# Last two blocks' closing gate stage reordered: middle block's gate deferred through DRAM, last block's gate moved to the seven-product scheme, row broadcast by transpose

A Trainium2 kernel in Tile, reviewed for correctness before it was run.

## The reference

~~~python
import jax, jax.numpy as jnp
from jax import lax
import numpy as np
D_MODEL = 1024
BATCH = 1
SEQ = 2048
DEPTH = 1
DEC_BATCH = 1
DEC_SEQ = 64
PAST_LEN = 512
CHUNK = 64
D_PLE = 256
D_A = 1024
CONV_W = 3
H_B = 8
K_B = 128
V_B = 128
D_B = H_B * V_B
SPLIT_SIZES = (D_A, D_A, D_A, D_A, H_B * K_B, H_B * K_B, D_B, D_B, D_MODEL, D_MODEL)
N_IN = 4 * D_A + 2 * H_B * K_B + 2 * D_B + 2 * D_MODEL
EPS = 1e-6
QK_SCALE = K_B ** -0.5
kernel_name = 'hybrid_shortconv_hgrn2_stream_step'
def rms_norm(x, g):
    xf = x.astype(jnp.float32)
    y = xf * lax.rsqrt(jnp.mean(xf * xf, axis=-1, keepdims=True) + EPS) * g.astype(jnp.float32)
    return y.astype(x.dtype)
def split_cols(z):
    out, off = [], 0
    for s in SPLIT_SIZES:
        out.append(z[..., off:off + s])
        off += s
    return out
def causal_conv3(u_ext, w):
    T = u_ext.shape[1] - (CONV_W - 1)
    out = w[0] * u_ext[:, 0:T]
    for j in range(1, CONV_W):
        out = out + w[j] * u_ext[:, j:j + T]
    return out
def hgrn2_block(S, q, k, v, logf):
    L = q.shape[1]
    b = jnp.cumsum(logf, axis=1)
    ref = b[:, (L - 1) // 2][:, None]
    qe = q * jnp.exp(b - ref)
    ke = k * jnp.exp(ref - b)
    causal = jnp.tril(jnp.ones((L, L), dtype=bool))
    att = jnp.where(causal, jnp.einsum('bthk,bshk->bhts', qe, ke), 0.0)
    o = jnp.einsum('bhts,bshv->bthv', att, v) + jnp.einsum('bthk,bhkv->bthv', q * jnp.exp(b), S)
    b_last = b[:, -1]
    S_new = jnp.exp(b_last)[..., None] * S + jnp.einsum('bshk,bshv->bhkv', k * jnp.exp(b_last[:, None] - b), v)
    return S_new, o
def hgrn2_scan(S0, q, k, v, logf):
    B, T = q.shape[0], q.shape[1]
    if T <= CHUNK:
        return hgrn2_block(S0, q, k, v, logf)
    n = T // CHUNK
    def to_chunks(a):
        return jnp.moveaxis(a.reshape((B, n, CHUNK) + a.shape[2:]), 1, 0)
    def step(S, xs):
        return hgrn2_block(S, xs[0], xs[1], xs[2], xs[3])
    S_fin, o = lax.scan(step, S0, (to_chunks(q), to_chunks(k), to_chunks(v), to_chunks(logf)))
    o = jnp.moveaxis(o, 0, 1).reshape(B, T, H_B, V_B)
    return S_fin, o
def encoder_layer(x, p, conv_hist, S0, lb, w_in, conv_w, g_pre, g_onorm, w_a_out, w_b_out, w_o,
                  g_post, g_ple, w_ple_gate, w_ple_proj):
    B, T = x.shape[0], x.shape[1]
    h = rms_norm(x, g_pre)
    proj = jnp.einsum('btd,dn->btn', h, w_in)
    vA, bA, cA, zA, q, f, iv, zB, gA, gB = split_cols(proj)
    u = cA * vA
    u_ext = jnp.concatenate([conv_hist.astype(u.dtype), u], axis=1)
    conv = causal_conv3(u_ext, conv_w)
    yA = jnp.einsum('btc,cd->btd', jax.nn.silu(zA) * bA * conv, w_a_out)
    new_conv = u_ext[:, -(CONV_W - 1):]
    fg = lb + (1.0 - lb) * jax.nn.sigmoid(f.astype(jnp.float32))
    logf = jnp.log(fg).reshape(B, T, H_B, K_B)
    kk = (1.0 - fg).reshape(B, T, H_B, K_B)
    qq = (jax.nn.silu(q.astype(jnp.float32)) * QK_SCALE).reshape(B, T, H_B, K_B)
    vv = iv.astype(jnp.float32).reshape(B, T, H_B, V_B)
    S_new, o = hgrn2_scan(S0.astype(jnp.float32), qq, kk, vv, logf)
    o = o * lax.rsqrt(jnp.mean(o * o, axis=-1, keepdims=True) + EPS)
    o = (o.reshape(B, T, D_B) * g_onorm.astype(jnp.float32)).astype(x.dtype)
    yB = jnp.einsum('btc,cd->btd', o * jax.nn.silu(zB), w_b_out)
    merged = jax.nn.sigmoid(gA) * yA + jax.nn.sigmoid(gB) * yB
    out = jnp.einsum('btd,de->bte', merged, w_o)
    x = x + rms_norm(out, g_post)
    gate = jax.nn.sigmoid(jnp.einsum('btd,de->bte', rms_norm(x, g_ple), w_ple_gate))
    x = x + jnp.einsum('btp,pd->btd', p.astype(x.dtype), w_ple_proj) * gate
    return x, new_conv, S_new
def setup_inputs(seed: int = 0) -> dict:
    key = jax.random.key(seed)
    ks = jax.random.split(key, 20)
    nrm = jax.random.normal
    f32 = jnp.float32
    return {
        'x_prompt': nrm(ks[0], (BATCH, SEQ, D_MODEL), f32),
        'x_sample': nrm(ks[1], (DEC_BATCH, DEC_SEQ, D_MODEL), f32),
        'state_conv': nrm(ks[2], (DEPTH, DEC_BATCH, CONV_W - 1, D_A), f32),
        'state_hgrn': 0.5 * nrm(ks[3], (DEPTH, DEC_BATCH, H_B, K_B, V_B), f32),
        'p_prompt': nrm(ks[4], (DEPTH, BATCH, SEQ, D_PLE), f32),
        'p_sample': nrm(ks[5], (DEPTH, DEC_BATCH, DEC_SEQ, D_PLE), f32),
        'w_in': nrm(ks[6], (DEPTH, D_MODEL, N_IN), f32) * D_MODEL ** -0.5,
        'conv_w': nrm(ks[7], (DEPTH, CONV_W, D_A), f32) * CONV_W ** -0.5,
        'lb_raw': 0.1 * nrm(ks[8], (DEPTH + 1, H_B * K_B), f32),
        'g_pre': 1.0 + 0.05 * nrm(ks[9], (DEPTH, D_MODEL), f32),
        'g_onorm': 1.0 + 0.05 * nrm(ks[10], (DEPTH, D_B), f32),
        'w_a_out': nrm(ks[11], (DEPTH, D_A, D_MODEL), f32) * D_A ** -0.5,
        'w_b_out': nrm(ks[12], (DEPTH, D_B, D_MODEL), f32) * D_B ** -0.5,
        'w_o': nrm(ks[13], (DEPTH, D_MODEL, D_MODEL), f32) * D_MODEL ** -0.5,
        'g_post': 1.0 + 0.05 * nrm(ks[14], (DEPTH, D_MODEL), f32),
        'g_ple': 1.0 + 0.05 * nrm(ks[15], (DEPTH, D_MODEL), f32),
        'w_ple_gate': nrm(ks[16], (DEPTH, D_MODEL, D_MODEL), f32) * D_MODEL ** -0.5,
        'w_ple_proj': nrm(ks[17], (DEPTH, D_PLE, D_MODEL), f32) * D_PLE ** -0.5,
    }
def reference(x_prompt, x_sample, state_conv, state_hgrn, p_prompt, p_sample, w_in, conv_w, lb_raw,
              g_pre, g_onorm, w_a_out, w_b_out, w_o, g_post, g_ple, w_ple_gate, w_ple_proj):
    lbs = jnp.cumsum(jax.nn.softmax(lb_raw.astype(jnp.float32), axis=0), axis=0)
    xp, xs = x_prompt, x_sample
    conv_p, hgrn_p, conv_s, hgrn_s = [], [], [], []
    for i in range(DEPTH):
        layer_w = (w_in[i], conv_w[i], g_pre[i], g_onorm[i], w_a_out[i], w_b_out[i], w_o[i],
                   g_post[i], g_ple[i], w_ple_gate[i], w_ple_proj[i])
        zero_conv = jnp.zeros((xp.shape[0], CONV_W - 1, D_A), xp.dtype)
        zero_S = jnp.zeros((xp.shape[0], H_B, K_B, V_B), jnp.float32)
        xp, cp, sp = encoder_layer(xp, p_prompt[i], zero_conv, zero_S, lbs[i], *layer_w)
        xs, cs, ss = encoder_layer(xs, p_sample[i], state_conv[i], state_hgrn[i], lbs[i], *layer_w)
        conv_p.append(cp)
        hgrn_p.append(sp)
        conv_s.append(cs)
        hgrn_s.append(ss)
    new_conv_prompt = jnp.stack(conv_p)
    new_hgrn_prompt = jnp.stack(hgrn_p)
    new_conv_sample = jnp.stack(conv_s)
    new_hgrn_sample = jnp.stack(hgrn_s)
    return (xp, xs, new_conv_prompt, new_hgrn_prompt, new_conv_sample, new_hgrn_sample)
_drawn_inputs = setup_inputs
def setup_inputs(seed=0):
    import zlib
    import numpy as np
    out = dict(_drawn_inputs(seed))
    spreads = {}
    factors = {'g_ple': 8.0}
    for name, (base, spread) in spreads.items():
        noise = np.random.default_rng([zlib.crc32(name.encode()), seed]).standard_normal(out[name].shape)
        drawn = base * np.exp(spread * noise) if base else spread * noise
        out[name] = __import__('jax').numpy.asarray(drawn.astype(out[name].dtype))
    for name, factor in factors.items():
        out[name] = (out[name] * factor).astype(out[name].dtype)
    return out
~~~

## The kernel before

This version passed the check below.

Parts that the change does not touch are left out, as marked.

~~~python
from contextlib import ExitStack, nullcontext
from functools import partial
from itertools import zip_longest
import concourse.bass as bass
import concourse.tile as tile
from concourse import mybir
from concourse.masks import make_identity
from concourse._compat import with_exitstack
F32 = mybir.dt.float32
F32R = mybir.dt.float32r
I32 = mybir.dt.int32
AF = mybir.ActivationFunctionType
ALU = mybir.AluOpType
PSUM = bass.MemoryType.PSUM
DRAM = bass.MemoryType.DRAM
P = 128
D = 1024
KB = D // P
KH = KB // 2
NH = 8
CH = 64
SEQ = 2048
DEC = 64
TOK = SEQ + DEC
PLE = 256
EPS = 1e-6
QK_SCALE = 128 ** -0.5
VA, BA, CA, ZA, QQ, FF, IV, ZB, GA, GB = range(10)
W_A, W_B, W_O, W_G = 80, 88, 96, 104
CUT = 1344
BN = 704
HN = BN // 2
NB = TOK // BN
RING = 52
HALVES = 9
LEAD = 7
# ... lines 37 to 52 left out
PRODUCTS = (
# ... lines 54 to 61 left out
IN_TURN = (("A11", "B11"), ("A12", "B21"), ("S2", "T2"), ("S3", "T3"), ("A22", "T4"), ("S1", "T1"), ("S4", "B22"))
# ... lines 63 to 79 left out
):
    nc = tc.nc
    V, A, G, T, SP = nc.vector, nc.scalar, nc.gpsimd, nc.tensor, nc.sync
    blocks = plan()
    NPART = max(len(b["parts"]) for b in blocks)
    const = ctx.enter_context(tc.tile_pool(name="const", bufs=1))
    wp = ctx.enter_context(tc.tile_pool(name="wp", bufs=4))
    ring = ctx.enter_context(tc.tile_pool(name="ring", bufs=RING))
    small = ctx.enter_context(tc.tile_pool(name="small", bufs=4))
    dram = ctx.enter_context(tc.tile_pool(name="dram", bufs=1, space=DRAM))
    psg = ctx.enter_context(tc.tile_pool(name="psg", bufs=5, space=PSUM))
    psa = ctx.enter_context(tc.tile_pool(name="psa", bufs=3, space=PSUM))
# ... lines 92 to 95 left out
    def rt(n=BN, dt=F32):
        t = ring.tile([P, BN + 4], dt, tag="r", name=nm("r"))
        return t if n is None else t[:, :n]
    def hf(n=HN):
        return ring.tile([P, HN + 32], F32, tag="hf", name=nm("hf"), bufs=HALVES)[:, :n]
    def ps_attn():
        return psa.tile([P, 512], F32, tag="pa", name=nm("pa"))
    def ps_gemm():
        return psg.tile([P, 512], F32, tag="pg", name=nm("pg"))[:, :HN]
    def spill(kind, j):
        return dram.tile([P, BN], F32, tag=f"{kind}{j}", name=nm(kind), bufs=2)
    ident = const.tile([P, P], F32, tag="ident", name="ident")
    make_identity(nc, ident)
    ones = const.tile([P, 1], F32, tag="ones", name="ones")
    V.memset(ones, 1.0)
    mhalf = const.tile([P, 1], F32, tag="mhalf", name="mhalf")
    V.memset(mhalf, -0.5)
    vec = const.tile([P, 9, KB], F32, tag="vec", name="vec")
    g_pre, g_on, g_post, g_ple = (vec[:, i, :] for i in range(4))
    cw = [vec[:, 4 + i, :] for i in range(3)]
    caus = const.tile([P, P], I32, tag="caus", name="caus")
    keep = const.tile([P, BN], F32, tag="keep", name="keep")
    atts = [
        const.tile([P, max(len(b["parts"][i]) for b in blocks), P], F32, tag=f"att{i}", name=f"att{i}") for i in range(NPART)
    ]
    lbt = const.tile([P, 4, KB], F32, tag="lbt", name="lbt")
    lb, omlb, nomlb, tmp = (lbt[:, i, :] for i in range(4))
    lb0, lb1 = vec[:, 7, :], vec[:, 8, :]
    hist_p = const.tile([P, KB, 2], F32, tag="histp", name="hist_p")
    V.memset(hist_p, 0.0)
    hist_s = const.tile([P, KB, 2], F32, tag="hists", name="hist_s")
    states = [None] * NH
    lone = [const.tile([P, 1, P], F32, tag=f"lone{i}", name=f"lone{i}") for i in range(3)]
    def constants():
# ... lines 130 to 148 left out
        V.tensor_scalar(nomlb, lb, 1.0, -1.0, ALU.mult, ALU.add)
    def split(src, hi, lo):
        return A.copy(hi, src).ins, V.tensor_tensor(lo, src, hi.bitcast(F32), ALU.subtract).ins
    def split_rt(src):
        hi, lo = rt(dt=F32R), rt(dt=F32R)
        split(src, hi, lo)
        return hi, lo
    def load_raw(src):
        raw = wp.tile([P, 4, P], F32, tag="raw", name=nm("raw"), bufs=5)
# ... lines 158 to 160 left out
    def low_tile():
# ... lines 162 to 164 left out
        return wp.tile([P, 4, P], F32R, tag="lo", name=nm("lo"))
    def sum_tile(dt=F32):
        return wp.tile([P, 4, P], dt, tag="s", name=nm("s"), bufs=3)
    def split_w(raw, key=None):
        hi = wp.tile([P, 4, P], F32R, tag="hi", name=nm("hi"))
# ... lines 170 to 174 left out
        lo = wp.tile([P, 4, P], F32R, tag="lo", name=nm("lo"))
        split(raw, hi, lo)
        if key is not None:
            lows[key] = dram.tile([P, 4, P], F32, tag=f"lo{key}", name=nm("low"), bufs=1)
            SP.dma_start(lows[key], lo.bitcast(F32))
        return hi, lo
    def load_w(idx, anew=False):
        parts = []
        for half_ in range(2):
# ... lines 184 to 190 left out
    def paced(dma):
        tc.add_manual_dep(
# ... lines 193 to 199 left out
    def hook():
        if hooks:
            step = hooks.pop(0)
            if step is not None:
                step()
    def run(gen, n=None):
        for i, _ in enumerate(gen):
            if n is not None and i + 1 == n:
                break
    sums = {}
    def keep_sum(name, i1, s):
        sums.setdefault(i1, {})[name] = dram.tile([P, 4, P], F32, tag=f"{name}_{i1}", name=nm(name), bufs=1)
        SP.dma_start(sums[i1][name], s)
        return split_w(s, (i1, name))
    def kept_w(i1, i2, name, anew=False):
        keys = dict(A11=(i1, 0), A12=(i1, 1), A22=(i2, 1))
        if name in keys:
            return split_w(load_raw(w_blk[keys[name]]), None if anew else keys[name])
        return split_w(load_raw(sums[i1][name]), (i1, name))
    def combined(i1, i2, first):
        with tc.high_priority():
            if not first:
# ... lines 222 to 236 left out
    def prepare_sums(firsts, ahead):
        groups = [(idx + g, idx + KH + g) for idx in firsts for g in range(KH)]
        def tile_of(dt=F32):
            return rt(4 * P, dt).rearrange("p (k c) -> p k c", c=P)
        def load(i1, i2):
# ... lines 242 to 245 left out
        def keep(name, i1, s):
            sums.setdefault(i1, {})[name] = dram.tile([P, 4, P], F32, tag=f"{name}_{i1}", name=nm(name), bufs=1)
            lows[i1, name] = dram.tile([P, 4, P], F32, tag=f"lo{name}_{i1}", name=nm("low"), bufs=1)
# ... lines 249 to 254 left out
        for n, (i1, _) in enumerate(groups):
# ... lines 256 to 268 left out
            yield
    def sgroup(i1, i2, hc, sink, first, mid=None, by_k=False):
        w = combined(i1, i2, first or i1 not in sums)
        ps, got = {}, {}
# ... lines 273 to 309 left out
    def half(t, h):
        return t[:, h * HN : (h + 1) * HN]
    def whole(x, y):
        if y is None:
            return x
# ... lines 315 to 317 left out
    def into(dst, x, y):
        if y is None:
            A.copy(dst, x)
        else:
            V.tensor_tensor(dst, x, y, ALU.add)
    def plain_group(i1, i2, hs, sink, raws=None, between=None):
        w, ps = {}, {}
        def split_of(c, h):
# ... lines 326 to 350 left out
        for c in range(2):
# ... lines 352 to 354 left out
            for h in range(2):
                sink(c, h, ps[c, h], None)
    def narrow(src):
        one = rt(dt=F32R)
        split(src, half(one, 0), half(one, 1))
        return half(one, 0), half(one, 1)
    def operand_of(raw, name, k):
        (b11, b12), (b21, b22) = ([half(raw[i], h) for h in range(2)] for i in (k, k + KH))
        if name == "T2":
# ... lines 364 to 369 left out
        return narrow(dict(B11=b11, B21=b21, T3=b12, T4=b21, T1=b11, B22=b22)[name])
    def in_turn(stages, operand):
        todo = [(st, n) for st in stages for n in range(7)]
        made = {0: operand}
# ... lines 374 to 377 left out
        for i, (st, n) in enumerate(todo):
# ... lines 379 to 381 left out
            for g in range(KH):
# ... lines 383 to 389 left out
                add = partial(T.matmul, ps, skip_group_check=not start)
                for k in range(KH):
                    xhi, xlo = xs[k]
                    add(hi[:, k, :], xhi, start=start and k == 0, stop=False)
                    add(hi[:, k, :], xlo, start=False, stop=False)
                    last[0] = add(lo[:, k, :], xhi, start=False, stop=k == KH - 1).ins
                if n == 0:
                    st["mid"].append(rt())
# ... lines 398 to 400 left out
                if n == 1:
                    st["sink"](g, 0, 0, ps, None)
                elif n == 2:
                    V.tensor_tensor(u2, u2, ps, ALU.add)
                elif n == 3:
                    with tc.high_priority():
                        A.copy(p7, ps)
                elif n == 4:
                    st["sink"](g, 1, 0, u2, ps)
                elif n == 5:
                    p5 = hf()
                    with tc.high_priority():
                        A.copy(p5, ps)
                    V.tensor_tensor(p7, p7, p5, ALU.add)
                    st["sink"](g, 1, 1, u2, p7)
                elif n == 6:
                    st["sink"](g, 0, 1, u2, ps)
                prepare(i + 1, g)
                hook()
            yield st["idx"], n
    def mm3(ps, w, act, k, c, ks=range(KB)):
        hi, lo = w[k // 4]
        xhi, xlo = act[k]
        T.matmul(ps, hi[:, k % 4, :], xhi[:, c], start=k == ks[0], stop=False)
        T.matmul(ps, hi[:, k % 4, :], xlo[:, c], start=False, stop=False)
        last[0] = T.matmul(ps, lo[:, k % 4, :], xhi[:, c], start=False, stop=k == ks[-1]).ins
    def cols_of(s):
        return slice(s["off"], s["off"] + s["n"])
    def gemm(idx, act, segs, anew=False):
        w = load_w(idx, anew)
        outs = []
        for s in segs:
# ... lines 433 to 438 left out
    def gemm_late(idxs, act, segs, late):
        ws = [load_w(i) for i in idxs]
        pss = [[ps_gemm() for _ in segs] for _ in idxs]
        ks = [k for k in range(KB) if k != late] + [late]
        for part in (ks[:-1], ks[-1:]):
            with placed() if len(part) == 1 else nullcontext():
                for row, w in zip(pss, ws):
                    for ps, s in zip(row, segs):
                        for k in part:
                            mm3(ps, w, act, k, cols_of(s), ks)
        return pss
    def gemm_by_k(idxs, act, segs, anew=False):
        ws = [load_w(i, anew) for i in idxs]
        pss = [[ps_gemm() for _ in segs] for _ in idxs]
        for k in range(KB):
            for row, w in zip(pss, ws):
                for ps, s in zip(row, segs):
                    mm3(ps, w, act, k, cols_of(s))
            if k % 2:
                hook()
        return pss
    def gemms(idx0, act, segs, by_k=False, late=KB - 1):
        j0, j1 = 0, KB
        if len(segs) > 1:
            yield from gemm_late([idx0, idx0 + 1], act, segs, late)
            j0 = 2
        if by_k:
            j1 -= 2
        for j in range(j0, j1):
            yield gemm(idx0 + j, act, segs)
        if by_k:
            yield from gemm_by_k([idx0 + j for j in range(j1, KB)], act, segs)
    def tiles_of(n):
        return [(i, min(i * P, n - P)) for i in range((n + P - 1) // P)]
    def rstd_of(ms_ap, out_ap, scale, start=0):
        scaled = V.tensor_scalar(out_ap, ms_ap, scale, EPS, ALU.mult, ALU.add).ins
        shape = [out_ap.shape[0], out_ap.shape[1]]
        G.tensor_tensor(out_ap, out_ap, mhalf[start : start + shape[0], :].to_broadcast(shape), ALU.pow)
        return scaled
    def cols_tile(n):
        return small.tile([P, (n + P - 1) // P], F32, tag=f"cols{n}", name=nm("cols"))
    def spread(cols, n):
        pb = ps_attn()
        with placed():
            for i, o in tiles_of(n):
                T.matmul(pb[:, o : o + P], cols[:, i : i + 1].to_broadcast([P, P]), ident, start=True, stop=True)
        return pb[:, :n]
    def spread_all(cols):
        rs = rt()
        for h in range(2):
            A.copy(half(rs, h), spread(cols[h], HN))
        return rs
    def col_rstd(acc, n):
        pc = ps_attn()
        cols = cols_tile(n)
        with placed():
            for i, o in tiles_of(n):
                T.matmul(pc[:, i : i + 1], acc[:, o : o + P], ones, start=True, stop=True)
        rstd_of(pc[:, : cols.shape[1]], cols, 1.0 / D)
        return cols
    def rms(acc, out, segs, copy=A.copy):
        cols = [col_rstd(acc[:, cols_of(sg)], sg["n"]) for sg in segs]
        yield
        for sg, col in zip(segs, cols):
            copy(out[:, cols_of(sg)], spread(col, sg["n"]))
        yield
    def sum_squares(j, src, acc, n):
        if j == 0:
            A.activation(acc, src, AF.Square)
        else:
            sq = rt(n)
            A.activation(sq, src, AF.Square)
            V.tensor_tensor(acc, acc, sq, ALU.add)
    def load_x(bl, k):
        t = rt()
        G.dma_start(t, x_fm[k * P : (k + 1) * P, bl["t0"] : bl["t0"] + BN])
        return t
    def row_rstd(bl, out):
        out.extend(cols_tile(HN) for _ in bl["segs"])
        todo = [(cols, s["t0"] + o, i) for cols, s in zip(out, bl["segs"]) for i, o in tiles_of(HN)]
        nxt = []
        for n in range(0, len(todo) + 2, 2):
            now, nxt = nxt, []
            for cols, o, i in todo[n : n + 2]:
                xts = [rt(512), rt(512)]
                for q, xt in enumerate(xts):
                    G.dma_start(xt, x_tok[o : o + P, q * 512 : q * 512 + 512])
                nxt.append((cols, i, xts))
            for cols, i, xts in now:
                sc = small.tile([P, 2], F32, tag="ss2", name=nm("ss2"))
                with behind_all(copies):
                    for q, xt in enumerate(xts):
                        A.activation(xt, xt, AF.Square, accum_out=sc[:, q : q + 1])
                V.tensor_tensor(sc[:, 0:1], sc[:, 0:1], sc[:, 1:2], ALU.add)
                rstd_of(sc[:, 0:1], cols[:, i : i + 1], 1.0 / D)
            yield
    def sums_of(hc, pair):
        (b11, b12), (b21, b22) = ([half(x, h) for h in range(2)] for x in pair)
# ... lines 537 to 540 left out
        V.tensor_tensor(half(t, 1), b21, half(t, 0), ALU.subtract)
        hi, lo = split_rt(s)
        hc["T3"].append((half(hi, 1), half(lo, 1)))
        hc["T1"].append((half(hi, 0), half(lo, 0)))
        hi, lo = rt(dt=F32R), rt(dt=F32R)
        done = split(t, hi, lo)
        hc["T2"].append((half(hi, 0), half(lo, 0)))
        hc["T4"].append((half(hi, 1), half(lo, 1)))
# ... lines 549 to 551 left out
    def operands(hc, rs, load):
        for i in range(KH):
            pair = []
            for k in (i, i + KH):
                pair.append(load(k))
                scaled_x(pair[-1], k, rs)
            hc["B11"].append(narrow(half(pair[0], 0)))
            sums_of(hc, pair)
            hi, lo = split_rt(pair[1])
            hc["B21"].append((half(hi, 0), half(lo, 0)))
            hc["B22"].append((half(hi, 1), half(lo, 1)))
            yield
    summed = []
    def first_operands(hc, rs, xs, hs):
        ends = []
        for k in range(KB):
            with behind_all(ends[k - 2][1:] if k >= 2 else ()):
                scaled_x(xs[k], k, rs)
            if k < KH:
                tiles = [rt(dt=F32R) for _ in range(2)]
                ends.append([split(half(xs[k], h), half(tiles[h], 0), half(tiles[h], 1)) for h in range(2)][-1])
                hs.append([(half(one, 0), half(one, 1)) for one in tiles])
            else:
                hi, lo = rt(dt=F32R), rt(dt=F32R)
                ends.append(split(xs[k], hi, lo))
                hs.append([(half(hi, h), half(lo, h)) for h in range(2)])
                hc["B11"].append(hs[k - KH][0])
# ... lines 579 to 584 left out
    def gate_sink(outs):
        def sink(c, h, x, y):
            if c == 0:
                A.activation(half(outs[0], h), whole(x, y), AF.Sigmoid)
# ... lines 589 to 595 left out
    def keep_gates(kept, kind, j, outs):
        for q, t in enumerate(outs):
            kept[kind, j + q] = spill(f"g{kind}_", j + q)
            G.dma_start(kept[kind, j + q], t)
    def gates(bl, hc, kept, first):
        groups = [(kind, j) for kind in (GA, GB) for j in range(0, KB, 2)]
        for kind, j in groups[: -1 if first else None]:
# ... lines 603 to 605 left out
            yield
    def path_a(bl, hc, a, first, extra, ready=None):
        for j in range(KB):
            next(extra, None)
# ... lines 610 to 655 left out
    def head_prep(bl, hc, hd, first, hs):
# ... lines 657 to 676 left out
        qc = small.tile([P, 2, BN // CH], F32, tag="qc", name=nm("qc"))
# ... lines 678 to 710 left out
    def head_attn(ip, gs, d, hd):
# ... lines 712 to 717 left out
        def tile3(i=None):
            if single and i is not None:
                return lone[i]
            if nt == 1:
                return small.tile([P, 1, P], F32, tag="one", name=nm("one"), bufs=5)
            return cols3(rt(nt * P), nt)
        def cols(t, g):
            end = g["off"] + ln
            return t[:, end - P : end]
# ... lines 727 to 754 left out
        if sample:
            cur = small.tile([P, P], F32, tag="s0", name=nm("s0"), bufs=1)
# ... lines 757 to 769 left out
        if g["end"]:
            end = small.tile([P, P], F32, tag="state", name=nm("state"), bufs=NH + 1)
# ... lines 772 to 789 left out
        ms = small.tile([P, 4], F32, tag="ms", name=nm("ms"))
# ... lines 791 to 802 left out
        yield
    def path_b(bl, hc, first, kept, fills, hs):
        def keep_z(hd, z):
            kept["o", hd] = spill("o", hd)
            G.dma_start(kept["o", hd], z)
        for hd in range(NH):
# ... lines 809 to 817 left out
            hooks.append(partial(keep_z, hd, d["z"]))
    def load_p(bl, queue):
        raws = [rt(), rt()]
        for k, raw in enumerate(raws):
            queue.dma_start(raw, p_fm[k * P : (k + 1) * P, bl["t0"] : bl["t0"] + BN])
        return raws
    def ple(bl, ph, kept, held=None, shared=False):
        for j in range(KB):
            if held is not None:
                hi, lo = held[j]
            else:
                raw = wp.tile([P, 4, P], F32, tag="raw", name=nm("raw"), bufs=5)[:, :2, :]
                SP.dma_start(raw, w_ple[j])
                with tc.high_priority():
                    hi = wp.tile([P, 4, P], F32R, tag="hi", name=nm("hi"))[:, :2, :]
# ... lines 833 to 849 left out
            else:
                kept["p", j] = spill("p", j)
                G.dma_start(kept["p", j], t)
                if not shared:
                    lows["p", j] = dram.tile([P, 2, P], F32, tag=f"lop{j}", name=nm("low"), bufs=1)
                    SP.dma_start(lows["p", j], lo.bitcast(F32))
            with behind_all((copied,) if hooks else ()):
                hook()
            yield
    def reload(d, pace=False):
        t = rt()
        dma = G.dma_start(t, d)
        if pace:
            paced(dma)
        return t
    def merge(bl, a, kept, extra):
        segs = bl["segs"]
        ob, m, mg, loaded = [], [], [], {}
        def fetch(kind, j):
            if j < KB:
                loaded[kind, j] = reload(kept[kind, j])
        fetch(GA, 0)
        fetch("o", 0)
        for j, pss in enumerate(gemms(W_A, a, segs)):
            fetch(GA, j + 1)
            fetch("o", j + 1)
            if j == KB - 1:
                fetch(GB, 0)
            sg = loaded.pop((GA, j))
            for s, ps in zip(segs, pss):
                V.tensor_tensor(sg[:, cols_of(s)], ps, sg[:, cols_of(s)], ALU.mult)
            m.append(sg)
            ob.append(split_rt(loaded.pop(("o", j))))
            if j in (2, 4, 6):
                next(extra, None)
        for j, pss in enumerate(gemms(W_B, ob, segs)):
            fetch(GB, j + 1)
            sg = loaded.pop((GB, j))
            for s, ps in zip(segs, pss):
                V.tensor_tensor(sg[:, cols_of(s)], ps, sg[:, cols_of(s)], ALU.mult)
            V.tensor_tensor(sg, sg, m[j], ALU.add)
            mg.append(split_rt(sg))
            if j in (0, 2, 4, 6, 7):
                next(extra, None)
        return mg
    def merge_in_turn(a, kept, mg, made):
        ob, m = [], []
        def gated(v, x, y):
            V.tensor_tensor(v, whole(x, y), v, ALU.mult)
        def sink_a(g, c, h, x, y):
            gated(half(m[g + c * KH], h), x, y)
        def sink_b(g, c, h, x, y):
            j = g + c * KH
            gated(half(mg[j], h), x, y)
            V.tensor_tensor(half(mg[j], h), half(mg[j], h), half(m[j], h), ALU.add)
            made(j, h)
        def loads(idx, n):
            kind, tiles = {
                (W_A, -1): (GA, m),
                (W_A, 1): (GA, m),
                (W_A, 3): ("o", ob),
                (W_A, 5): ("o", ob),
                (W_A, 6): (GB, mg),
                (W_B, 1): (GB, mg),
            }.get((idx, n), (None, m))
            if kind is not None:
                tiles.extend(reload(kept[kind, j], n >= 0) for j in range(len(tiles), len(tiles) + KH))
        return [
            dict(idx=W_A, raw=a, sink=sink_a, anew=("A11", "A12")),
            dict(idx=W_B, raw=ob, sink=sink_b, anew=("A11", "A12")),
        ], loads
    def final_out(segs, mg, xo, acc, late):
        for j, pss in enumerate(gemms(W_O, mg, segs, True, late)):
            xo.append(rt())
            for s, ps in zip(segs, pss):
                A.copy(xo[j][:, cols_of(s)], ps)
            if j < KB - 2:
                sum_squares(j, xo[j], acc, BN)
            yield
        for j in range(KB - 2, KB):
            sum_squares(j, xo[j], acc, BN)
        yield
    def out_in_turn(mg, xo, acc):
        xo.extend(rt() for _ in range(KB))
        begun = set()
        def sink(g, c, h, x, y):
            v = half(xo[g + c * KH], h)
            into(v, x, y)
            sum_squares(int(h in begun), v, half(acc, h), HN)
            begun.add(h)
        return dict(idx=W_O, raw=mg, sink=sink, anew=())
    def final_norm(bl, segs, xo, acc, h2, kept):
        c = slice(segs[0]["off"], segs[-1]["off"] + HN)
        n = len(segs) * HN
        acc2, rs, rs2 = rt(), rt(), rt()
        xks = []
        def fetch():
            j = len(xks)
            if j < KB:
                xks.append(rt())
                G.dma_start(xks[j][:, c], x_fm[j * P : (j + 1) * P, segs[0]["t0"] : segs[0]["t0"] + n])
        for _ in range(2 if bl["last"] else 4):
            fetch()
        copy = V.tensor_copy if bl["last"] else A.copy
        yield from rms(acc, rs, segs, copy)
        for j in range(KB):
            fetch()
            xj = xo[j][:, c]
            V.scalar_tensor_tensor(xj, xj, g_post[:, j : j + 1], rs[:, c], ALU.mult, ALU.mult)
            V.tensor_tensor(xj, xj, xks[j][:, c], ALU.add)
            for i in (j - 1,) if 0 < j < KB - 1 else (j - 1, j) if j else ():
                sum_squares(i, xo[i][:, c], acc2[:, c], n)
            yield
        yield from rms(acc2, rs2, segs, copy)
        for j in range(KB):
            xj = xo[j][:, c]
            if kept is not None:
                kept["x", j] = spill("x", j)
                G.dma_start(kept["x", j], xo[j])
            if len(h2) <= j:
                h2.append((rt(dt=F32R), rt(dt=F32R)))
            t = rt()
            V.scalar_tensor_tensor(t[:, c], xj, g_ple[:, j : j + 1], rs2[:, c], ALU.mult, ALU.mult)
            split(t[:, c], h2[j][0][:, c], h2[j][1][:, c])
            yield
    def final_gate(bl, segs, xo, h2, kept, anew=False):
        c = slice(segs[0]["off"], segs[-1]["off"] + HN)
        for j in range(KB):
            if not bl["last"]:
                pss = gemm(W_G + j, h2, segs)
            elif j == 0:
                both = gemm_by_k([W_G, W_G + 1], h2, segs, anew)
                pss = both[0]
            else:
                pss = both[1] if j == 1 else gemm(W_G + j, h2, segs, anew)
            xj = reload(kept["x", j]) if ("x", j) in kept else xo[j]
            pj = kept["p", j] if bl["last"] else reload(kept["p", j])
            t = rt()
            for s, ps in zip(segs, pss):
                A.activation(t[:, cols_of(s)], ps, AF.Sigmoid)
            V.tensor_tensor(t[:, c], pj[:, c], t[:, c], ALU.mult)
            V.tensor_tensor(t[:, c], t[:, c], xj[:, c], ALU.add)
            (SP if bl["last"] and j >= KB - 2 else G).dma_start(y_fm[j * P : (j + 1) * P, segs[0]["t0"] : segs[0]["t0"] + len(segs) * HN], t[:, c])
            yield
    def spread_out(*plans):
        def steps(todo):
            with behind_all(m for m in copies + adds if m is not None):
                for gen, n in todo:
                    run(gen, n)
        for counts in zip_longest(*(plan for _, plan in plans), fillvalue=0):
            todo = [(gen, n) for (gen, _), n in zip(plans, counts) if n]
            hooks.append(partial(steps, todo) if todo else None)
    kepts = [{} for _ in blocks]
    A.dma_start(vec, vecs)
    A.dma_start(hist_s, hist0)
    with tc.high_priority():
        ph0 = load_p(blocks[0], SP)
        raws = [rt(4 * P).rearrange("p (j k c) -> p j k c", j=2, c=P) for _ in range(KH)]
        raws = [raw[:, j] for raw in raws for j in range(2)]
        rows, xs, w1 = [], [], {}
        places = [(s["t0"] + o, q * 512) for s in blocks[0]["segs"] for _, o in tiles_of(HN) for q in range(2)]
        def ask_ple(*js):
            for j in js:
                SP.dma_start(raws[j], w_ple[j])
        def ask_rows(n):
            for r, c in places[len(rows) : len(rows) + n]:
                rows.append(rt(512))
                SP.dma_start(rows[-1], x_tok[r : r + P, c : c + 512])
        def ask_x(n):
            for k in range(len(xs), len(xs) + n):
                xs.append(rt())
                SP.dma_start(xs[k], x_fm[k * P : (k + 1) * P, :BN])
        def ask_w(h):
            for c in range(2):
# ... lines 1024 to 1028 left out
        ask_ple(6, 7)
        ph1 = load_p(blocks[1], SP)
        ask_x(1)
        ask_w(0)
# ... lines 1033 to 1035 left out
        def held_split(j):
            both = rt(4 * P, F32R).rearrange("p (h k c) -> p h k c", h=2, c=P)
            held.append((both[:, 0], both[:, 1]))
            return split(raws[j], *held[j])
        def split_p(raws):
            out = [(rt(dt=F32R), rt(dt=F32R)) for _ in raws]
            return out, [split(raw, *hl) for raw, hl in zip(raws, out)][-1]
        ph, done = split_p(ph0)
        with behind_all(done):
            done = [held_split(j) for j in range(2)][-1]
    first_ple = ple(blocks[0], ph, kepts[0], held, True)
    ss = small.tile([P, 2, 6], F32, tag="rows", name="rows", bufs=1)
    for n in range(4):
# ... lines 1049 to 1059 left out
        with placed():
            run(first_ple, 1)
        with behind_all(done):
            for j in (n + 2,) if n < 3 else (5, 6, 7):
                done = held_split(j)
    for _ in range(2):
        with placed():
            run(first_ple, 1)
    with behind_all((*done, *copies)):
        ph, done = split_p(ph1)
    for _ in range(2):
        with placed():
            run(first_ple, 1)
    with behind_all(done):
        rs = rt()
        cols = [spread(ss[:, 0, 3 * h : 3 * h + 3], HN) for h in range(2)]
        done = A.copy(half(rs, 0), cols[0]).ins, V.tensor_copy(half(rs, 1), cols[1]).ins
    run(first_ple)
    hc, hs = new_operands(), []
    ops = first_operands(hc, rs, xs, hs)
    second_ple = ple(blocks[1], ph, kepts[1], held)
    with behind_all(done):
        run(ops, 2)
    def next_k():
        run(ops, 1)
        with placed():
            run(second_ple, 1)
    outs = [rt(), rt()]
    with behind_all(done):
        plain_group(GB * 8 + KB - 2, GB * 8 + KB - 1, hs, gate_sink(outs), w1, next_k)
    keep_gates(kepts[0], GB, KB - 2, outs)
    run(second_ple)
    run(ops)
    constants()
    fills = gates(blocks[0], hc, kepts[0], True)
    for bi, bl in enumerate(blocks):
        first, kept = bi == 0, kepts[bi]
        segs = bl["segs"]
        path_b(bl, hc, first, kept, fills, hs if first else None)
        run(fills)
        a = []
        nxt = None if bl["last"] else blocks[bi + 1]
        cols, a_first = [], []
        rows = row_rstd(nxt, cols) if nxt else iter(())
        sums_ahead = prepare_sums((W_A, W_B), True) if first else prepare_sums((W_O,), False) if bi == 1 else iter(())
        def side(rows, sums_):
            for j in range(KB):
                if 1 <= j <= 4:
                    next(rows, None)
                if j >= 3:
                    next(sums_, None)
                yield
        def ready():
            a_first.extend(narrow(half(t, 0)) for t in a[:KH])
        path_a(bl, hc, a, first, side(rows, iter(()) if first else sums_ahead), None if first else ready)
        assert not hooks
        if first:
            next(sums_ahead)
        mg, xo, h2, acc = [], [], [], rt()
        if first:
            mg = merge(bl, a, kept, sums_ahead)
        else:
            parts = [None] * KB
            def made(j, h):
                if nxt:
                    if parts[j] is None:
                        parts[j] = rt(dt=F32R), rt(dt=F32R)
                    split(half(mg[j], h), *(half(t, h) for t in parts[j]))
            stages, loads = merge_in_turn(a, kept, mg, made)
            if not nxt:
                stages.append(out_in_turn(mg, xo, acc))
            loads(W_A, -1)
            for idx, n in in_turn(stages, a_first):
                loads(idx, n)
                if (idx, n) == (W_B, 5) and not nxt:
                    ph = [split_rt(raw) for raw in load_p(bl, G)]
                if (idx, n) == (W_O, 4):
                    norms = [final_norm(bl, [s], xo, acc, h2, None) for s in segs]
                    spread_out((norms[0], (1, 0, 1, 1, 1, 1, 1, 1)))
            if nxt:
                mg = parts
        if nxt:
            hc = new_operands()
            ops = operands(hc, spread_all(cols), partial(load_x, nxt))
            for j, _ in enumerate(final_out(segs, mg, xo, acc, KB - 1 if first else KH - 1)):
                if j in (1, 3, 5, 7):
                    run(ops, 1)
            fills = gates(nxt, hc, kepts[bi + 1], False)
            norm = final_norm(bl, segs, xo, acc, h2, kept)
            spread_out((norm, (0, 1, 0, 1) + (0, 1, 0) * KB + (1, 0, 1) + (0, 1) * KB))
            run(fills, LEAD)
            assert not hooks
            run(final_gate(bl, segs, xo, h2, kept))
        else:
            gate = [final_gate(bl, [s], xo, h2, kept, anew=s is segs[1]) for s in segs]
            spread_out((norms[0], (2, 1, 0, 0, 1, 1, 4, 4)), (norms[1], (0,) * 6 + (1, 1) + (2, 2, 2, 2, 1, 0, 1, 3, 3, 2)))
            run(ple(bl, ph, kept))
            run(gate[0])
            assert not hooks
            run(gate[1])
    G.dma_start(conv_p, hist_p)
    G.dma_start(conv_s, hist_s)
def kernel(**inputs):
    import numpy as np
    import concourse.bacc as bacc
    from concourse.bass_utils import run_bass_kernel_spmd
    i = {k: np.asarray(v) for k, v in inputs.items()}
    def blocked(w):
        k, n = w.shape
        return w.reshape(k // P, P, n // P, P).transpose(2, 1, 0, 3)
    def tokens(prompt, sample):
        return np.concatenate([prompt[:CUT], sample, prompt[CUT:]], 0)
    x = tokens(i["x_prompt"][0], i["x_sample"][0])
    p = tokens(i["p_prompt"][0, 0], i["p_sample"][0, 0])
    w = np.concatenate([blocked(i[k][0]) for k in ("w_in", "w_a_out", "w_b_out", "w_o", "w_ple_gate")], 0)
    w = w.reshape(-1, P, 2, 4, P).transpose(0, 2, 1, 3, 4)
    rows = [i[k][0] for k in ("g_pre", "g_onorm", "g_post", "g_ple")] + list(i["conv_w"][0]) + list(i["lb_raw"])
    vecs = np.stack(rows).reshape(9, KB, P).transpose(2, 0, 1)
    arrays = dict(
        x_tok=x,
        x_fm=x.T,
        p_fm=p.T,
        w_blk=w,
        w_ple=blocked(i["w_ple_proj"][0]),
# ... lines 1184 to 1187 left out
    arrays = {k: np.ascontiguousarray(v) for k, v in arrays.items()}
    outs = dict(y_fm=(D, TOK), conv_p=(P, KB, 2), conv_s=(P, KB, 2), hgrn_p=(NH, P, P), hgrn_s=(NH, P, P))
    nc = bacc.Bacc("TRN2", target_bir_lowering=False, num_devices=1)
    args = {k: nc.dram_tensor(k, a.shape, mybir.dt.from_np(a.dtype), kind="ExternalInput").ap() for k, a in arrays.items()}
    args |= {k: nc.dram_tensor(k, s, F32, kind="ExternalOutput").ap() for k, s in outs.items()}
    with tile.TileContext(nc) as tc:
        hybrid_step(tc, **args)
    r = run_bass_kernel_spmd(nc, [arrays], core_ids=[0]).results[0]
    y = np.ascontiguousarray(r["y_fm"].T)
    conv = [np.ascontiguousarray(r[k].transpose(2, 1, 0)).reshape(1, 1, 2, D) for k in ("conv_p", "conv_s")]
    st = [r[k].reshape(1, 1, NH, P, P) for k in ("hgrn_p", "hgrn_s")]
# ... lines 1199 to 1201 left out
~~~

## The change

The middle block no longer runs its final gate at its own end. It spills the normalised rows, and the last block reloads and splits them, so that this gate's matmuls cover the last block's two final norms. The last block's own gate then uses the seven-product `in_turn` scheme, with the `W_G` weight sums prepared during `path_a`. The broadcast in `spread` becomes a TensorE transpose instead of a matmul against the identity.

~~~diff
--- before.py
+++ after.py
@@ -480,9 +480,9 @@
     def spread(cols, n):
         pb = ps_attn()
         with placed():
             for i, o in tiles_of(n):
-                T.matmul(pb[:, o : o + P], cols[:, i : i + 1].to_broadcast([P, P]), ident, start=True, stop=True)
+                T.transpose(pb[:, o : o + P], cols[:, i : i + 1].to_broadcast([P, P]), ident)
         return pb[:, :n]
     def spread_all(cols):
         rs = rt()
         for h in range(2):
@@ -937,9 +937,9 @@
             into(v, x, y)
             sum_squares(int(h in begun), v, half(acc, h), HN)
             begun.add(h)
         return dict(idx=W_O, raw=mg, sink=sink, anew=())
-    def final_norm(bl, segs, xo, acc, h2, kept):
+    def final_norm(bl, segs, xo, acc, h2, kept, raw=False):
         c = slice(segs[0]["off"], segs[-1]["off"] + HN)
         n = len(segs) * HN
         acc2, rs, rs2 = rt(), rt(), rt()
         xks = []
@@ -966,32 +966,50 @@
             if kept is not None:
                 kept["x", j] = spill("x", j)
                 G.dma_start(kept["x", j], xo[j])
             if len(h2) <= j:
-                h2.append((rt(dt=F32R), rt(dt=F32R)))
-            t = rt()
+                h2.append(rt() if raw else (rt(dt=F32R), rt(dt=F32R)))
+            t = h2[j] if raw else rt()
             V.scalar_tensor_tensor(t[:, c], xj, g_ple[:, j : j + 1], rs2[:, c], ALU.mult, ALU.mult)
-            split(t[:, c], h2[j][0][:, c], h2[j][1][:, c])
+            if not raw:
+                split(t[:, c], h2[j][0][:, c], h2[j][1][:, c])
+            elif kept is not None:
+                kept["h2", j] = spill("h2", j)
+                G.dma_start(kept["h2", j], t)
+                h2[j] = None
             yield
-    def final_gate(bl, segs, xo, h2, kept, anew=False):
-        c = slice(segs[0]["off"], segs[-1]["off"] + HN)
+    def final_gate(bl, segs, h2, kept):
         for j in range(KB):
-            if not bl["last"]:
-                pss = gemm(W_G + j, h2, segs)
-            elif j == 0:
-                both = gemm_by_k([W_G, W_G + 1], h2, segs, anew)
-                pss = both[0]
-            else:
-                pss = both[1] if j == 1 else gemm(W_G + j, h2, segs, anew)
-            xj = reload(kept["x", j]) if ("x", j) in kept else xo[j]
-            pj = kept["p", j] if bl["last"] else reload(kept["p", j])
+            pss = gemm(W_G + j, h2, segs)
+            xj, pj = reload(kept["x", j]), reload(kept["p", j])
             t = rt()
             for s, ps in zip(segs, pss):
                 A.activation(t[:, cols_of(s)], ps, AF.Sigmoid)
-            V.tensor_tensor(t[:, c], pj[:, c], t[:, c], ALU.mult)
-            V.tensor_tensor(t[:, c], t[:, c], xj[:, c], ALU.add)
-            (SP if bl["last"] and j >= KB - 2 else G).dma_start(y_fm[j * P : (j + 1) * P, segs[0]["t0"] : segs[0]["t0"] + len(segs) * HN], t[:, c])
+            V.tensor_tensor(t, pj, t, ALU.mult)
+            V.tensor_tensor(t, t, xj, ALU.add)
+            G.dma_start(y_fm[j * P : (j + 1) * P, bl["t0"] : bl["t0"] + BN], t)
             yield
+    def rows_again(kept, h2):
+        for _ in range(2):
+            for j in range(len(h2), len(h2) + KH):
+                hi, lo = rt(dt=F32R), rt(dt=F32R)
+                paced(G.dma_start(lo.bitcast(F32), kept["h2", j]))
+                h2.append((hi, lo))
+            yield
+            for hi, lo in h2[-KH:]:
+                split(lo.bitcast(F32), hi, lo)
+            yield
+    def gate_in_turn(bl, h2, xo, kept):
+        def sink(g, c, h, x, y):
+            j = g + c * KH
+            v = whole(x, y)
+            gate = hf() if y is None else v
+            A.activation(gate, v, AF.Sigmoid)
+            V.tensor_tensor(gate, gate, half(kept["p", j], h), ALU.mult)
+            V.tensor_tensor(gate, gate, half(xo[j], h), ALU.add)
+            o = bl["t0"] + h * HN
+            (SP if (c, h) == (0, 1) else G).dma_start(y_fm[j * P : (j + 1) * P, o : o + HN], gate)
+        return dict(idx=W_G, raw=h2, sink=sink, anew=())
     def spread_out(*plans):
         def steps(todo):
             with behind_all(m for m in copies + adds if m is not None):
                 for gen, n in todo:
@@ -1100,9 +1118,9 @@
         a = []
         nxt = None if bl["last"] else blocks[bi + 1]
         cols, a_first = [], []
         rows = row_rstd(nxt, cols) if nxt else iter(())
-        sums_ahead = prepare_sums((W_A, W_B), True) if first else prepare_sums((W_O,), False) if bi == 1 else iter(())
+        sums_ahead = prepare_sums((W_A, W_B), True) if first else prepare_sums((W_O,) if nxt else (W_G,), False)
         def side(rows, sums_):
             for j in range(KB):
                 if 1 <= j <= 4:
                     next(rows, None)
@@ -1127,15 +1145,17 @@
                     split(half(mg[j], h), *(half(t, h) for t in parts[j]))
             stages, loads = merge_in_turn(a, kept, mg, made)
             if not nxt:
                 stages.append(out_in_turn(mg, xo, acc))
+                rows2 = []
+                again = rows_again(kepts[bi - 1], rows2)
             loads(W_A, -1)
             for idx, n in in_turn(stages, a_first):
                 loads(idx, n)
-                if (idx, n) == (W_B, 5) and not nxt:
-                    ph = [split_rt(raw) for raw in load_p(bl, G)]
+                if idx == W_O and n in (0, 2, 3, 5):
+                    next(again)
                 if (idx, n) == (W_O, 4):
-                    norms = [final_norm(bl, [s], xo, acc, h2, None) for s in segs]
+                    norms = [final_norm(bl, [s], xo, acc, h2, None, True) for s in segs]
                     spread_out((norms[0], (1, 0, 1, 1, 1, 1, 1, 1)))
             if nxt:
                 mg = parts
         if nxt:
@@ -1144,20 +1164,24 @@
             for j, _ in enumerate(final_out(segs, mg, xo, acc, KB - 1 if first else KH - 1)):
                 if j in (1, 3, 5, 7):
                     run(ops, 1)
             fills = gates(nxt, hc, kepts[bi + 1], False)
-            norm = final_norm(bl, segs, xo, acc, h2, kept)
+            norm = final_norm(bl, segs, xo, acc, h2, kept, not first)
             spread_out((norm, (0, 1, 0, 1) + (0, 1, 0) * KB + (1, 0, 1) + (0, 1) * KB))
             run(fills, LEAD)
             assert not hooks
-            run(final_gate(bl, segs, xo, h2, kept))
+            if first:
+                run(final_gate(bl, segs, h2, kept))
         else:
-            gate = [final_gate(bl, [s], xo, h2, kept, anew=s is segs[1]) for s in segs]
-            spread_out((norms[0], (2, 1, 0, 0, 1, 1, 4, 4)), (norms[1], (0,) * 6 + (1, 1) + (2, 2, 2, 2, 1, 0, 1, 3, 3, 2)))
+            spread_out((norms[0], (2, 0, 1, 1, 2, 2, 2, 2)), (norms[1], (0, 1, 1, 0, 1, 1, 2, 2, 2, 1, 1, 2, 2, 2, 2)))
+            raws = load_p(bl, G)
+            for j, _ in enumerate(final_gate(blocks[bi - 1], segs, rows2, kepts[bi - 1])):
+                if j == 3:
+                    ph = [split_rt(raw) for raw in raws]
             run(ple(bl, ph, kept))
-            run(gate[0])
             assert not hooks
-            run(gate[1])
+            first_rows = [narrow(half(t, 0)) for t in h2[:KH]]
+            run(in_turn([gate_in_turn(bl, h2, xo, kept)], first_rows))
     G.dma_start(conv_p, hist_p)
     G.dma_start(conv_s, hist_s)
 def kernel(**inputs):
     import numpy as np
~~~

## The check

The check is the build for the chip, then a run in the instruction-level simulator with its race detector on. The run must end, and the outputs must be finite and agree with the reference within bounds. The ways it can end:

A. it passes
B. a data race: two accesses to the same memory (SBUF, PSUM or DRAM) that nothing orders, a PSUM bank conflict among them
C. a semaphore race: a wait that different increments can meet, or an increment or clear that is not ordered with a wait and can change what the wait sees
D. deadlock or hang: instructions wait on each other for ever, whether the build finds the cycle, the simulator stops, or the run times out
E. NaN or inf turns up in an output or on the way
F. wrong values: finite, but they differ from the reference by more than the check allows
G. a read of memory that was never written or still holds another tile's data, or an access out of bounds
H. the build refuses the kernel: no space, an operand or instruction that the hardware rules do not allow, or a check of the builder such as low-precision accumulation
I. the chip stops the program with an error

## The review, before the run

**Highest risk: step counts of the generators driven by hooks.** `final_norm` does its work only as it is advanced. Its yields are 2 (`rms`), 8 (first loop), 2 (`rms`) and 8 (second loop), 20 in all. `run(gen, n)` advances exactly `n`, so row `j = 7` of the second loop is produced only by the 20th advance.

- Middle block: `(0, 1, 0, 1) + (0, 1, 0) * KB + (1, 0, 1) + (0, 1) * KB` gives 2+8+2+8 = 20. Complete.
- Last block, `norms[1]`: `(0, 1, 1, 0, 1, 1, 2, 2, 2, 1, 1, 2, 2, 2, 2)` gives 20. Complete.
- Last block, `norms[0]`: the first plan `(1, 0, 1, 1, 1, 1, 1, 1)` gives 7. The new plan `(2, 0, 1, 1, 2, 2, 2, 2)` gives 12. The total is 19. The old plan `(2, 1, 0, 0, 1, 1, 4, 4)` gave 13, and 7+13 = 20.

Traced from 7 (rows 0–4 of the first loop done): 2 reaches rows 5 and 6, and 1 reaches row 7. The next 1 is the second `rms` column step. The first 2 after that is the copy and second-loop row 0, and the last three 2s are rows 1–6. Row 7 for half 0 never runs. Nothing advances `norms[0]` afterwards. `assert not hooks` sees only an empty list, not an unfinished generator.

`norms[1]` does reach row 7. It finds `len(h2) <= 7`, appends `rt()` and writes only `c = HN:2*HN`. So `h2[7]` exists and has a slot, but columns 0–351 have no writer.

The reader is `gate_in_turn` with `raw=h2`. For product 1, `operand_of(raw, "B21", 3)` takes `half(raw[7], 0)` and passes it to `narrow`, whose `split` begins with `A.copy(hi, src)`. That slot belongs to a heavily recycled 52-slot ring, so those bytes are an earlier tile's. The simulator should refuse the read there, before any output comparison. Nothing fails in Python, because the list entry exists.

**Hooks available.** The plan has 15 entries. The deferred `final_gate` makes 16 `gemm` segment passes and `ple` offers 8 more hooks, so the assertion passes.

**Transpose in `spread`.** The Trainium skill's tensor-engine page gives `out = in.T @ identity`, the product the matmul formed. All operands are F32. The third tile (offset 224) overlaps the second in columns 224–255 with the same values, in order on one engine. Safe.

**`rows_again`.** It has four yields, and `n in (0, 2, 3, 5)` advances it four times. The DMA goes into `lo.bitcast(F32)`, so nothing is cast. `split(lo.bitcast(F32), hi, lo)` subtracts in place after the ACT copy; Tile orders the read, the `hi` dependency and the overwrite. Safe.

**DRAM spills.** `h2{j}` is written by one block only. `x{j}` and the spilled `p{j}` have two users in two buffers. The middle block writes all 704 columns of each `h2` tile before its store. Safe.

**Deferred `final_gate`.** It receives the last block's `segs` but uses only their column positions; the output address uses the middle block's `bl["t0"]`. Safe.

**`W_G` sums.** Four groups get up to five `next(sums_)` calls in `path_a`, the same cadence the middle block uses for `W_O`. The sums exist before `in_turn` reads them.

**Ring space.** Late in `W_O` the count is about 8 `mg` + 8 `xo` + 1 `acc` + 16 `rows2` + 8 operands + 4 mid + up to 7 for the norm, about 52. This is tight, but `mg` is released as `B22` is prepared. In the deferred gate the count is around 46–50. A slot deadlock is possible but not shown.

**Gate sink.** It uses one `hf` tile per result; half indices and the `y_fm` address agree. PSUM tiles come from the same pools under Tile's ordering.

**Least trust:** the `norms[0]` plan in the last block's second `spread_out`.

A 4%, B 1%, C 1%, D 6%, E 3%, F 3%, G 79%, H 2%, I 1%.

Forecast: G

## The result

The version read memory that it had not written, or went out of bounds.

~~~text
RuntimeError: Attempt to read data for sbuf tensor r_7399_31746 (id: 5517) accessed memory that's potentially conflicting with
  - r_7347_31445 (line 97, id: 5474)
~~~

## The repair

A later version passed the same check. Against the failing version:

~~~diff
--- before.py
+++ after.py
@@ -1166,19 +1166,19 @@
                     run(ops, 1)
             fills = gates(nxt, hc, kepts[bi + 1], False)
             norm = final_norm(bl, segs, xo, acc, h2, kept, not first)
             spread_out((norm, (0, 1, 0, 1) + (0, 1, 0) * KB + (1, 0, 1) + (0, 1) * KB))
             run(fills, LEAD)
             assert not hooks
             if first:
                 run(final_gate(bl, segs, h2, kept))
         else:
-            spread_out((norms[0], (2, 0, 1, 1, 2, 2, 2, 2)), (norms[1], (0, 1, 1, 0, 1, 1, 2, 2, 2, 1, 1, 2, 2, 2, 2)))
+            spread_out((norms[0], (3, 0, 1, 1, 2, 2, 2, 2)), (norms[1], (0, 1, 1, 0, 1, 1, 2, 2, 2, 1, 1, 2, 2, 2, 2)))
             raws = load_p(bl, G)
             for j, _ in enumerate(final_gate(blocks[bi - 1], segs, rows2, kepts[bi - 1])):
                 if j == 3:
                     ph = [split_rt(raw) for raw in raws]
             run(ple(bl, ph, kept))
             assert not hooks
             first_rows = [narrow(half(t, 0)) for t in h2[:KH]]
             run(in_turn([gate_in_turn(bl, h2, xo, kept)], first_rows))
     G.dma_start(conv_p, hist_p)
~~~

## Why

**The fault.** The plan for `norms[0]` in the last block stops one advance short. `final_norm` yields 20 times: 2 in the first `rms`, 8 in the first row loop, 2 in the second `rms`, and 8 in the loop that writes `h2`. `run(gen, n)` advances it exactly `n` times.

The first plan, `(1, 0, 1, 1, 1, 1, 1, 1)`, gives 7 advances. The changed plan, `(2, 0, 1, 1, 2, 2, 2, 2)`, gives 12, so the total is 19. The earlier plan, `(2, 1, 0, 0, 1, 1, 4, 4)`, gave 13, for 20.

**How the message comes about.** Advances 13 to 20 write rows 0 to 7 of `h2`, so the 19th ends after row 6. For half 0, this never runs for `j = 7`:

`V.scalar_tensor_tensor(t[:, c], xj, g_ple[:, j : j + 1], rs2[:, c], ALU.mult, ALU.mult)`

The plan of `norms[1]` sums to 20, so that generator does reach `j = 7`. It finds `len(h2) <= j`, appends a fresh `rt()` and writes only columns 352 to 703. The list therefore has eight entries and the tile has a slot, but columns 0 to 351 have no writer. `assert not hooks` checks that the list is empty, not that a generator has finished.

`gate_in_turn` then takes `raw=h2`. In `IN_TURN` the second product uses `B21`. With `k = 3`, `operand_of` takes `half(raw[7], 0)`, and `narrow` passes it to `split`, which reads it twice. Those bytes of the recycled ring slot still belong to an earlier tile.

The message fits. The tensor read carries the `r` prefix of `rt`, and line 97, given for the tile it conflicts with, is the `ring.tile` line in `rt` when counted from the marked omissions.

**The repair.** It changes one number, the first entry of that plan, from 2 to 3. The sum becomes 13 and the total 20. The steps then run as first-loop rows 5 to 7, the two `rms` steps, and second-loop rows 0 to 7. Half 0 of `h2[7]` is written before the gate reads it.

This cures the fault, because the missing values are now computed. It does not hide the read: the reader and the columns it reads are unchanged. The repaired version passed with the rest of the change intact, so these had no part in the failure:

- the transpose in `spread`
- `rows_again` and the `h2` spills
- the `W_G` sums
- the sink in `gate_in_turn`

**Not settled.** The message names no instruction. The body of `nm` is left out, so the numbers 7399 and 7347 cannot be tied to `h2[7]` or to a particular earlier tile. Part of `in_turn`'s operand preparation is left out too, so it is not shown that the `B21` split was the first read of those bytes. Within `split` the ACT copy reads first, because the DVE subtraction takes its result `hi`. What the outputs would have held without the check is not run.

## On a chip

Yes, by the code: nothing writes columns 0 to 351 of `h2[7]`, so the chip would take whatever the ring slot last held as the last 128 normalised features of the last block's first 352 tokens, and that block's gate would be computed from them. No page or run shown describes a chip check that would object, so wrong results without an error are the likely outcome; not run on a chip.

## The review in hindsight

The review was right in both letter and place. The step that decided it was adding both plans of the same generator, because `norms[0]` is driven by two separate `spread_out` calls: "the first plan `(1, 0, 1, 1, 1, 1, 1, 1)` gives 7. The new plan `(2, 0, 1, 1, 2, 2, 2, 2)` gives 12. The total is 19." Comparing this with the 20 yields of `final_norm` and with the old plan's 13 showed that row 7 of half 0 was missing.

The second useful step was asking why no Python error would stop the build. `norms[1]` appends the missing list entry and fills only its own half. That separates a half-written tile, case G, from an index error while the kernel is being built.

The review then named a concrete reader, `operand_of(raw, "B21", 3)`, so the forecast rested on an actual read and not merely on a missing write. The repair, which raises that plan by one, confirms the count.

The ring-space figures ("about 52", "around 46–50") were estimates that the printed lines do not fully support. The review marked a deadlock there as not shown and gave it little weight, so they did not affect the result.

## What to carry to other kernels

When a generator is advanced by hand-written step counts, add the counts over every plan that drives it and compare the total with its yields whenever a schedule is retuned. An assertion that the hook list is empty does not show that a generator ran to its end. Where two producers fill halves of one tile, check each half for its own writer, because the tile's existence and one written half hide the missing one.
